# A change to a kernel

A Trainium2 kernel in raw Bass. Each change is traced through the code before it is run; then its result is given, and at the end why.

## The inputs

From the reference program:

~~~python
D_MODEL = 1024
BATCH = 1
SEQ = 512
DEPTH = 2
GRID_W = 64
CTX_LEN = 256
N_EVEN = (DEPTH + 1) // 2
N_ODD = DEPTH // 2
RMS_EPS = 1e-6
POOL_WIDTH = D_MODEL // 2
POOL_WINDOWS = (2, 4, 8, 16)
POOL_GROUP = POOL_WIDTH // len(POOL_WINDOWS)
HG_WIDTH = D_MODEL // 2
HG_HEAD_DIM = 128
HG_HEADS = HG_WIDTH // HG_HEAD_DIM
HG_CHUNK = 64
AB_IN = POOL_WIDTH + 5 * HG_WIDTH
AB_MIX = POOL_WIDTH + HG_WIDTH
ATT_HEAD_DIM = 128
ATT_HEADS = D_MODEL // ATT_HEAD_DIM
ATT_KV_HEADS = 2
ATT_GROUP = ATT_HEADS // ATT_KV_HEADS
ATT_IN = (ATT_HEADS + 2 * ATT_KV_HEADS) * ATT_HEAD_DIM
Q_BLOCK = 128
ROPE_THETA = 10000.0
FFN_HIDDEN = ((8 * D_MODEL + 3 * 256 - 1) // (3 * 256)) * 256
F32 = jnp.float32
N_A_LAYERS = DEPTH // 2
N_B_LAYERS = DEPTH - N_A_LAYERS
GATED_NORM_EPS = 1e-5
SSM_EXPAND = 2
SSM_D_INNER = SSM_EXPAND * D_MODEL
SSM_HEAD_DIM = 64
SSM_N_HEADS = SSM_D_INNER // SSM_HEAD_DIM
SSM_N_GROUPS = 8
SSM_D_STATE = 128
SSM_CONV = 4
SSM_CHUNK = 128
FFN_DIM = 2816
def setup_inputs(seed=0):
    out = dict(first_inputs(seed))
    for name, value in second_inputs(seed + 1).items():
        if name != "x":
            out[name + "_2"] = value
    return out
def setup_inputs(seed=0):
    import zlib
    import numpy as np
    out = dict(_drawn_inputs(seed))
    spreads = {}
    factors = {'norm_g': 2.796,
     'hg_lower': 8.0,
     'hg_onorm_g': 8.0,
     'att_qnorm_g': 8.0,
     'att_knorm_g': 8.0,
     'a_norm_2': 4.427,
     'ssm_conv_b_2': 4.906,
     'ssm_d_2': 200.0,
     'ssm_norm_2': 6.759,
     'kv_norm_2': 8.0,
     'b_norm_2': 8.0,
     'ffn_norm_2': 6.104}
    for name, (base, spread) in spreads.items():
        noise = np.random.default_rng([zlib.crc32(name.encode()), seed]).standard_normal(out[name].shape)
        drawn = base * np.exp(spread * noise) if base else spread * noise
        out[name] = __import__('jax').numpy.asarray(drawn.astype(out[name].dtype))
    for name, factor in factors.items():
        out[name] = (out[name] * factor).astype(out[name].dtype)
    return out
~~~

## The kernel

This version passes the check below. Parts that the changes do not touch are left out, as marked.

~~~python
import numpy as np
import concourse.bass as bass
from concourse import mybir
from contextlib import ExitStack
P = 128
D = 1024
ND = D // P
TL, TC = 512, 256
TA = TL + TC
HID = 2816
NH = HID // P
EPS = 1e-6
# ... lines 13 to 42 left out
def upto(taken, n, seed=0):
    return taken[0], taken[1] + n + seed
# ... lines 45 to 53 left out
def build(nc, xT, ctxT, cvec, vecs, cst, ada0n, ada0, ada1, w_ab_in, w_ab_out, w_pool, w_f0u, w_f0d, w_att_in, w_att_out,
# ... lines 55 to 58 left out
    with ctx:
# ... lines 60 to 69 left out
        K = 1024
# ... lines 71 to 93 left out
        ps = [two[i // 2][:, 512 * (i % 2):512 * (i % 2) + 512] for i in range(8)]
# ... lines 95 to 100 left out
        def arena(name, shape, off, dt=f32):
            return at(name, shape, A0 + off, dt)
# ... lines 103 to 133 left out
        def sig(eng, ins, taken, n=1):
            sent[taken] = sent.get(taken, 0) + n
            ins.then_inc(taken[0], n)
            eng.wait_ge(*upto(taken, sent[taken]))
# ... lines 138 to 161 left out
        class Gemm(Phase):
            def __init__(self, w, tiles, parts, kt, rhs, t=TL, ctx_rhs=None, ctx_from=0, evac_act=None, evac_dve=None,
                         peel=(), gate=None, gate_k=None, gate_c=None, rows=None, table=None, hi_act=False, side=None, gate_ctx=None,
# ... lines 165 to 171 left out
                self.evac_act, self.evac_dve, self.gate, self.gate_k, self.rows = evac_act, evac_dve, gate, gate_k, rows
# ... lines 173 to 189 left out
            def sp(self, sp):
                def turn(i, a):
                    for j in range(RAW):
# ... lines 193 to 195 left out
                        if self.rows:
                            self.rows.sp(sp, i, a, j)
                        self.side.sp(sp, i, j)
                self.loops(sp, turn)
            def pool(self, pool):
                def turn(i, a):
                    for j in range(RAW):
# ... lines 203 to 218 left out
                        nc.gpsimd.tensor_tensor(lo[:, 0:self.kt], w_raw[j][:, 0:self.kt], hi[:, 0:self.kt].bitcast(f32), ALU.subtract).then_inc(split_done, 1)
# ... lines 220 to 290 left out
            def dve(self, dve):
# ... lines 292 to 294 left out
                elif self.rows:
                    self.loops(dve, lambda i, a: self.rows.dve(dve, i, a))
# ... lines 297 to 307 left out
        class OutGemm(Phase):
# ... lines 309 to 339 left out
            def pool(self, pool):
                for c in range(ND * self.parts):
# ... lines 342 to 348 left out
                    nc.gpsimd.tensor_tensor(lo, raw, hi.bitcast(f32), ALU.subtract).then_inc(split_done, 1)
# ... lines 350 to 458 left out
        class AddGainTail(AddTail):
# ... lines 460 to 467 left out
            def rest(self, g, dve, k):
                dve.wait_ge(*upto(self.hi, k + 1))
                nc.vector.tensor_tensor(h_lo[:, k], g.out(k), h_hi[:, k].bitcast(f32), ALU.subtract).then_inc(mm_free, 1)
            def dve(self, g, dve, t):
                if t:
                    self.rest(g, dve, t - 1)
# ... lines 474 to 476 left out
                if t == ND - 1:
                    self.rest(g, dve, t)
# ... lines 479 to 538 left out
        class NormAddGainTail(NormAddTail):
# ... lines 540 to 563 left out
            def dve_end(self, dve):
                dve.wait_ge(*upto(self.rstd_ready, 1))
                for k in range(ND + 2):
# ... lines 567 to 571 left out
                    if k >= 2:
                        dve.wait_ge(*upto(self.hi, k - 1))
                        nc.vector.scalar_tensor_tensor(h_lo[:, k - 2], x[:, k - 2], self.next_gain(k - 2), h_hi[:, k - 2].bitcast(f32), ALU.mult, ALU.subtract).then_inc(self.lo[0], 1)
# ... lines 575 to 650 left out
        class Apply(Phase):
# ... lines 652 to 660 left out
            def dve(self, dve):
# ... lines 662 to 664 left out
                for k in range(self.nt + 1):
# ... lines 666 to 668 left out
                    if k >= 1:
# ... lines 670 to 672 left out
                        if self.shift:
                            ins = nc.vector.scalar_tensor_tensor(self.lo(q), src, self.shift(q), hi, ALU.add, ALU.subtract)
                        else:
                            ins = nc.vector.tensor_tensor(self.lo(q), src, hi, ALU.subtract)
# ... lines 677 to 737 left out
        class AdaTurns:
            def __init__(self, rows, first, per, until):
                self.rows, self.first, self.per, self.until = rows, first, per, until
            def sp(self, sp, i, a, j):
                pair = RAW * i + j - 3
                if 0 <= pair < RAW * self.until:
                    for q in range(2):
                        self.rows.load(sp, self.first + 2 * pair + q, q)
            def dve(self, dve, i, a, part=0, parts=1):
                if a < self.until:
                    for q in range(part * self.per // parts, (part + 1) * self.per // parts):
                        self.rows.chunk(dve, self.first + self.per * i + q, (self.rows.m0 + self.first) // 2 + (self.per // 2) * i + q // 2, q % 2)
# ... lines 750 to 810 left out
        class CtxNormSide(Side):
# ... lines 812 to 834 left out
            def dve(self, dve, t, q):
                if t == 2:
                    dve.wait_ge(*upto(self.c_rstd, 1))
                    for k in range(ND + 1):
                        if k < ND:
                            sig(nc.vector, nc.vector.scalar_tensor_tensor(cn_wk[k % 2][:], xc[:, k], self.gain(k), rstd_c[:], ALU.mult, ALU.mult), self.scaled)
                        if k >= 1:
                            dve.wait_ge(*upto(self.hi, k))
                            sig(nc.vector, nc.vector.scalar_tensor_tensor(ch_lo[:, k - 1], cn_wk[(k - 1) % 2][:], self.shift(k - 1), ch_hi[:, k - 1].bitcast(f32), ALU.add, ALU.subtract), self.lo)
        h_lat_lo = arena("h_lat_lo", [P, ND, TL], 98 * K, f32r)
        class LatChainSide(Side):
# ... lines 846 to 854 left out
            def dve(self, dve, i, q):
# ... lines 856 to 869 left out
                if 17 <= h < 21:
                    for k in (2 * (h - 17), 2 * (h - 17) + 1):
                        dve.wait_ge(*upto(self.hi, k + 1))
                        sig(nc.vector, nc.vector.scalar_tensor_tensor(h_lat_lo[:, k], self.place(k), self.shift(k), h_hi[:, k].bitcast(f32), ALU.add, ALU.subtract), self.lo)
# ... lines 874 to 899 left out
        class CtxChainSide(Side):
# ... lines 901 to 906 left out
            def dve_first(self, dve):
# ... lines 908 to 915 left out
                for k in range(ND + 1):
                    if k < ND:
                        sig(nc.vector, nc.vector.scalar_tensor_tensor(w[k % 2], xc[:, k], self.gain(k), rstd_c[:], ALU.mult, ALU.mult), self.norm)
                    if k >= 1:
                        dve.wait_ge(*upto(self.hi, k))
                        sig(nc.vector, nc.vector.scalar_tensor_tensor(c_lo[:, k - 1], w[(k - 1) % 2], self.shift(k - 1), c_hi[:, k - 1].bitcast(f32), ALU.add, ALU.subtract), self.lo)
# ... lines 922 to 1056 left out
        class HgPrep(Phase):
            def __init__(self):
                super().__init__()
                self.val = loaded(2)
                self.diff, self.lb = cnt.take("lb_diff", 1), cnt.take("lb_ready", 1)
# ... lines 1062 to 1066 left out
            def dve(self, dve):
                sig(nc.vector, nc.vector.tensor_tensor(small[:, 24:32], V("hg_lower", 0, 8), V("hg_lower", 8, 8), ALU.subtract), self.diff)
                dve.wait_ge(self.lb[0], self.lb[1] + 1)
                vstep(nc.vector.tensor_scalar(omlv, lbv, -1.0, 1.0, ALU.mult, ALU.add))
            def act(self, act):
                act.wait_ge(self.diff[0], self.diff[1] + 1)
                sig(nc.scalar, nc.scalar.activation(lbv, small[:, 24:32], ACT.Sigmoid), self.lb)
        class Windows:
# ... lines 1075 to 1077 left out
            def dve(self, g, dve, turn):
# ... lines 1079 to 1084 left out
                for w in (2 * turn, 2 * turn + 1):
# ... lines 1086 to 1098 left out
                    nc.vector.scalar_tensor_tensor(u[:, CTX], s_ctx, 0.5 / half, u[:, CTX], ALU.mult, ALU.subtract)
                    sig(nc.vector, nc.vector.scalar_tensor_tensor(u[:, LAT], s_lat, 0.5 / half, u[:, LAT], ALU.mult, ALU.subtract), self.ready)
# ... lines 1101 to 1113 left out
        class Hgrn(Phase):
            def __init__(self, gate, windows):
# ... lines 1116 to 1129 left out
                for h in range(n + 1):
                    t = h - 1
                    def use(slot, *what):
                        self.place[what] = slot
                        self.uses.append(what)
# ... lines 1135 to 1170 left out
            def ready(self, *use):
                return upto(self.in_ps, self.signalled.index(use) + 1)
            def freed(self, what, h, i=0):
                if what == "diag":
                    return upto(self.diag, h + 1)
                if what == "v":
                    return upto(self.v_read, h + 1)
                if what == "level":
                    return upto(self.masked, 5 * h + i + 1) if i < 5 else upto(self.blocks, 2 * h + i - 4)
                if what == "k":
                    return upto(self.k_read, 2 * h + i + 1)
                if what == "kv":
                    return upto(self.chained, h + 1)
                if what == "o":
                    return upto(self.o_read, h + 1)
                if what == "sum":
                    return upto(self.sum_read, h + 1)
                return upto(self.pool_lo, self.pool_at.index(h) + 1)
# ... lines 1189 to 1193 left out
            def pe(self, pe):
                pe.wait_ge(*self.gate)
                def open_slot(*use):
                    at_ = self.uses.index(use)
# ... lines 1198 to 1234 left out
                def tail_o(t, part):
# ... lines 1236 to 1240 left out
                    for c in range(3 * part, 3 * part + 3):
                        dst = self.chunks("o", t)[:, c]
                        states = [(d, self.order(d).index(c) - 1) for d in range(2) if self.order(d).index(c)]
# ... lines 1244 to 1356 left out
            def dve(self, dve):
# ... lines 1358 to 1387 left out
                def rest(t):
                    dve.wait_ge(*upto(self.mix_hi, t + 1))
                    nc.vector.tensor_tensor(mix_lo[4 + t][:], z[:, 11 + 4 * t], mix_hi[4 + t][:].bitcast(f32), ALU.subtract).then_inc(self.mix_lo[0], 1)
# ... lines 1391 to 1395 left out
                def pool_lo(g):
                    dve.wait_ge(*upto(self.pool_hi, self.pool_at.index(g) + 1))
                    nc.vector.scalar_tensor_tensor(mix_lo[g][:], self.slot("pool", g)[:, 0:TA], V("pool_scale", g),
                                                   mix_hi[g][:].bitcast(f32), ALU.mult, ALU.subtract).then_inc(self.pool_lo[0], 1)
# ... lines 1400 to 1419 left out
                for h in range(HEADS + 1):
                    t = h - 1
                    if h < HEADS:
# ... lines 1423 to 1427 left out
                        if t >= 1:
                            rest(t - 1)
                        step(h, 1)
                        mask(h, 1)
                    else:
                        rest(t - 1)
# ... lines 1434 to 1454 left out
                rest(HEADS - 1)
# ... lines 1456 to 1470 left out
        class Swiglu:
# ... lines 1472 to 1487 left out
            def dve(self, g, dve, i, a):
                for q in range(2):
# ... lines 1490 to 1494 left out
                    nc.vector.tensor_tensor(self.hid(self.lo_buf, i, q), val, self.hid(self.hi_buf, i, q).bitcast(f32),
                                            ALU.subtract).then_inc(mm_free, 2)
# ... lines 1497 to 1618 left out
        class NextGain(Side):
# ... lines 1620 to 1635 left out
            def dve(self, dve, i, n):
                if (i, n) != (2, 3):
                    return
                for k in range(ND):
                    dve.wait_ge(*upto(self.hi, k + 1))
                    nc.vector.tensor_tensor(h_lo[:, k], ps[4 + k % 2][:], h_hi[:, k].bitcast(f32), ALU.subtract).then_inc(self.lo[0], 1)
# ... lines 1642 to 1692 left out
        class Attention(Phase):
# ... lines 1694 to 1703 left out
            def col(self, u, what):
                i = 32 + 4 * (u % 4) + ("max", "neg", "sum", "inv").index(what)
                return small[:, i:i + 1]
            def pe(self, pe):
                def scores(u):
                    head = self.heads[u // 4]
                    if u >= 2:
                        pe.wait_ge(*upto(self.p_exp, u - 1))
                    for keys, a, w in head["keys"]:
                        last = nc.tensor.matmul(two[u % 2][:, a:a + w], head["q"][u % 4], keys, start=True, stop=True)
                    last.then_inc(self.qk[0], 1)
                def turned(u):
                    pe.wait_ge(*upto(self.p_normed, u + 1))
                    for g in range(2):
                        if u >= 1:
                            pe.wait_ge(*upto(self.pt_copied, 2 * u + g - 1))
                        for c in range(4 * g, 4 if g == 0 else 6):
                            last = nc.tensor.transpose(ps[4 + g][:, c % 4 * P:(c % 4 + 1) * P], s_buf[u % 4][:, c * P:(c + 1) * P], ident[:])
                        last.then_inc(self.pt[0], 1)
                def values(h, quarter):
                    if quarter == 0:
                        if h == 0:
                            pe.wait_ge(*self.tokens.done)
                        if h >= 2:
                            pe.wait_ge(*upto(self.lo, h - 1))
                        pe.wait_ge(*upto(self.pt_copied, 8 * h + 8))
                    for c in ((0, 1), (2,), (3, 4), (5,))[quarter]:
                        last = nc.tensor.matmul(ps[6 + h % 2][:], self.heads[h]["values"][c], pt_buf[h % 2][:, c], start=c == 0, stop=c == 5)
                    if quarter == 3:
                        last.then_inc(self.pv[0], 1)
                nq = len(self.heads)
                for u in range(self.n + 6):
                    if u % 16 == 0 and u < self.n:
                        pe.wait_ge(*upto(self.rope.roped, nq + u // 16 + 1))
                    if 0 <= u - 2 < self.n:
                        turned(u - 2)
                    if u < self.n:
                        scores(u)
                    if u == 0:
                        self.tokens.turn(pe)
                    if u >= 6:
                        values((u - 6) // 4, (u - 6) % 4)
            def dve(self, dve):
                for u in range(self.n + 7):
                    if 0 <= u - 1 < self.n:
                        m = u - 1
                        dve.wait_ge(*upto(self.p_exp, m + 1))
                        sig(nc.vector, nc.vector.reciprocal(self.col(m, "inv"), self.col(m, "sum")), self.p_inv)
                        p = s_buf[m % 4][:]
                        nc.vector.tensor_scalar(p, p, self.col(m, "inv"), None, ALU.mult).then_inc(self.p_normed[0], 1)
                    if u < self.n:
                        dve.wait_ge(*upto(self.qk, u + 1))
                        sig(nc.vector, nc.vector.tensor_reduce(self.col(u, "max"), two[u % 2][:, 0:6 * P], AX.X, ALU.max), self.row_max)
                        sig(nc.vector, nc.vector.tensor_scalar(self.col(u, "neg"), self.col(u, "max"), -SCALE, None, ALU.mult), self.neg_max)
                    if u >= 10 and (u - 10) % 4 == 0:
                        h = (u - 10) // 4
                        dve.wait_ge(*upto(self.hi, h + 1))
                        nc.vector.tensor_tensor(self.heads[h]["lo"], ps[6 + h % 2][:], self.heads[h]["hi"].bitcast(f32), ALU.subtract).then_inc(self.lo[0], 1)
            def act(self, act):
                for u in range(self.n + 6):
                    if 0 <= u - 2 < self.n:
                        m = u - 2
                        h, n = m // 4, m % 4
                        if h >= 2 and n == 0:
                            act.wait_ge(*upto(self.pv, h - 1))
                        for g in range(2):
                            c0, c1 = 4 * g, 4 if g == 0 else 6
                            act.wait_ge(*upto(self.pt, 2 * m + g + 1))
                            nc.scalar.copy(pt_buf[h % 2][:, c0:c1, n * P:(n + 1) * P],
                                           ps[4 + g][:, 0:(c1 - c0) * P].rearrange("p (j t) -> p j t", j=c1 - c0)).then_inc(self.pt_copied[0], 1)
                    if u < self.n:
                        act.wait_ge(*upto(self.neg_max, u + 1))
                        if u >= 4:
                            act.wait_ge(*upto(self.pt, 2 * (u - 4) + 2))
                        nc.scalar.activation(s_buf[u % 4][:], two[u % 2][:, 0:6 * P], ACT.Exp, bias=self.col(u, "neg"), scale=SCALE,
                                             accum_out=self.col(u, "sum")).then_inc(self.p_exp[0], 1)
                    if u >= 9 and (u - 9) % 4 == 0:
                        h = (u - 9) // 4
                        act.wait_ge(*upto(self.pv, h + 1))
                        nc.scalar.copy(self.heads[h]["hi"], ps[6 + h % 2][:]).then_inc(self.hi[0], 1)
        kv = arena("kv", [P, 12, TL], 32 * K)
        q2 = arena("q2", [P, 24, TL], 56 * K)
        v2 = arena("v2", [P, 24, P], 104 * K)
        o2_hi = [arena(f"o2_hi{h}", [P, TL], (56 + 2 * h) * K, f32r) for h in range(8)]
        o2_lo = [arena(f"o2_lo{h}", [P, TL], (72 + 2 * h) * K, f32r) for h in range(8)]
        d_band, d_mask = arena("d_band", [P, 1024], 116 * K), arena("d_mask", [P, 256], 120 * K)
        band_r, mask2_r = arena("band_r", [P, 1024], 116 * K, f32r), arena("mask2_r", [P, 256], 120 * K, f32r)
        d_p = [arena(f"d_p{i}", [P, 1024], 4 * K * i) for i in range(4)]
        d_pt = [arena(f"d_pt{i}", [P, 8, P], (16 + 4 * i) * K) for i in range(2)]
# ... lines 1793 to 1799 stand in the diff
                super().__init__()
                self.product, self.tokens, self.early, self.val = product, tokens, early, loaded(2)
                n, u = 8, 16
                self.masks = cnt.take("lc_hi", 2)
                self.qk, self.row_max, self.neg_max = cnt.take("qk_in_ps", u), cnt.take("row_max", u), cnt.take("neg_max", u)
                self.p_exp, self.p_ln, self.lse = cnt.take("p_exp", u), cnt.take("hg_k_read", u), cnt.take("lc_norm", u)
                self.p_inv, self.p_normed = cnt.take("p_inv", u), cnt.take("p_normed", u)
                self.pt, self.pt_copied, self.pv = cnt.take("pt_in_ps", 2 * u), cnt.take("pt_copied", 2 * u), cnt.take("pv_in_ps", u)
                self.far, self.rows, self.bounded, self.weight = cnt.take("hg_v_read", n), cnt.take("hg_o_ready", n), cnt.take("hg_chained", n), cnt.take("hg_rstd", n)
                self.diff, self.mixed = cnt.take("hg_stepped", 2 * n), cnt.take("hg_gated", n)
                self.hi, self.lo = cnt.take("att_hi", n), cnt.take("att_lo", n)
                self.done = upto(self.lo, n)
# ... lines 1812 to 1818 stand in the diff
                    a, w = CST[name]
                    sp.dma_start(dst[:], cst[:, a:a + w]).then_inc(phase_in, 16)
            def pe(self, pe):
                def scores(u):
                    h, dst = u // 2, two[u % 2]
                    if u >= 2:
                        pe.wait_ge(*upto(self.p_exp, u - 1))
                    for b in range(2):
                        m = mask2_r[:].unsqueeze(1).to_broadcast([P, 2, 256]) if u % 2 else band_r[:, 512 * b:512 * b + 512]
                        nc.tensor.matmul(dst[:, 512 * b:512 * b + 512], ident_r[:], m, start=True, stop=False)
                        for n in (2 * b, 2 * b + 1):
                            for e in range(2 if u % 2 else 1):
                                if u % 2:
                                    q, k, w = q2[:, 8 * (e + 1) + h], kv[:, 2 * (e + 1) + h // 4, n * P:(n + 1) * P], P
                                elif n:
                                    q, k, w = q2[:, h], kv[:, h // 4, (n - 1) * P:(n + 1) * P], 256
                                else:
                                    q, k, w = q2[:, h], kv[:, h // 4, 0:P].unsqueeze(1).to_broadcast([P, 2, P]), 256
                                last = nc.tensor.matmul(dst[:, 256 * n + P * e:256 * n + P * e + w], q[:, n * P:(n + 1) * P], k, start=False,
                                                        stop=n % 2 == 1 and P * e + w == 256)
                    last.then_inc(self.qk[0], 1)
                def turned(u):
                    pe.wait_ge(*upto(self.p_normed, u + 1))
                    blocks = self.blocks(u)
                    for g in range(2):
                        if u >= 1:
                            pe.wait_ge(*upto(self.pt_copied, 2 * u + g - 1))
                        for j, (n, e) in enumerate(blocks[4 * g:4 * g + 4]):
                            last = nc.tensor.transpose(ps[4 + g][:, j * P:(j + 1) * P], d_p[u % 4][:, 256 * n + P * e:256 * n + P * e + P], ident[:])
                        last.then_inc(self.pt[0], 1)
                def values(u):
                    h, dst = u // 2, ps[6 + u % 2]
                    if u == 0:
                        pe.wait_ge(*self.tokens.done)
                    if u >= 2:
                        pe.wait_ge(*(upto(self.bounded, h) if u % 2 else upto(self.diff, 2 * h - 1)))
                    blocks = self.blocks(u)
                    for j, (n, e) in enumerate(blocks):
                        if j % 4 == 0:
                            pe.wait_ge(*upto(self.pt_copied, 2 * u + j // 4 + 1))
                        v = v2[:, (2 * (e + 1) + h // 4) * 4 + n] if u % 2 else v2[:, h // 4 * 4 + n - 1 + e]
                        last = nc.tensor.matmul(dst[:, n * P:(n + 1) * P], v, d_pt[u % 2][:, j], start=e == 0 or (n, 0) not in blocks, stop=e == 1)
                    last.then_inc(self.pv[0], 1)
                def spread(h):
                    pe.wait_ge(*upto(self.lse, 2 * h + 2))
                    pe.wait_ge(*upto(self.far, h + 1))
                    for n in range(4):
                        nc.tensor.matmul(ps[7][:, n * P:(n + 1) * P], self.col(2 * h, "lse")[:, n:n + 1].to_broadcast([P, P]), ident[:], start=n == 0, stop=False)
                    for c in range(4):
                        last = nc.tensor.matmul(ps[7][:, :].rearrange("p (i r) -> p r i", r=4)[:, c], self.col(2 * h + 1, "lse")[:, c:c + 1].to_broadcast([P, P]),
                                                ident[:], start=False, stop=c == 3)
                    last.then_inc(self.rows[0], 1)
                pe.wait_ge(*upto(self.masks, 2))
                for u in range(16 + 3):
                    if u < 2:
# ... lines 1874 to 1901 stand in the diff
                        sig(nc.vector, nc.vector.reciprocal(self.col(m, "inv"), self.col(m, "sum")), self.p_inv)
                        p = d_p[m % 4][:, :].rearrange("p (n k) -> p n k", n=4)
                        nc.vector.tensor_tensor(p, p, self.col(m, "inv").unsqueeze(2).to_broadcast([P, 4, 256]), ALU.mult).then_inc(self.p_normed[0], 1)
# ... lines 1905 to 1925 stand in the diff
                nc.scalar.copy(band_r[:], d_band[:]).then_inc(self.masks[0], 1)
                nc.scalar.copy(mask2_r[:], d_mask[:]).then_inc(self.masks[0], 1)
                for u in range(16 + 5):
                    if 0 <= u - 2 < 16:
                        m = u - 2
                        if m >= 2:
                            act.wait_ge(*upto(self.pv, m - 1))
                        for g in range(2):
                            e = 4 if m % 2 or g == 0 else 3
                            act.wait_ge(*upto(self.pt, 2 * m + g + 1))
                            nc.scalar.copy(d_pt[m % 2][:, 4 * g:4 * g + e], ps[4 + g][:, 0:e * P].rearrange("p (j t) -> p j t", j=e)).then_inc(self.pt_copied[0], 1)
                    h = (u - 5) // 2
                    if u % 2 == 1 and 0 <= h < 8:
                        act.wait_ge(*upto(self.bounded, h + 1))
                        astep(nc.scalar.activation(d_w[:], d_w[:], ACT.Exp))
                        astep(nc.scalar.activation(d_w[:], d_w[:], ACT.Ln, bias=ones[:, 0:1]))
                        nc.scalar.activation(d_w[:], d_w[:], ACT.Exp, scale=-1.0).then_inc(self.weight[0], 1)
                    if u < 16:
# ... lines 1944 to 1950 stand in the diff
                        sig(nc.scalar, ins, self.p_exp)
                        nc.scalar.activation(self.col(u, "ln"), self.col(u, "sum"), ACT.Ln).then_inc(self.p_ln[0], 1)
                    if 0 <= u - 2 < 16 and u % 2 == 1:
                        m = u - 2
                        act.wait_ge(*upto(self.pv, m + 1))
                        if m >= 5:
                            act.wait_ge(*upto(self.mixed, (m - 5) // 2 + 1))
                        nc.scalar.copy(d_far[m // 2 % 2][:].rearrange("p (i r) -> p r i", r=4), ps[7][:, :].rearrange("p (r i) -> p r i", r=4)).then_inc(self.far[0], 1)
                    if u % 2 == 1 and 0 <= h < 8:
                        act.wait_ge(*upto(self.mixed, h + 1))
                        act.wait_ge(*upto(self.qk, 2 * h + 2))
                        nc.scalar.copy(o2_hi[h][:], d_out[h % 2][:]).then_inc(self.hi[0], 1)
        zx = arena("zx", [P, 48, TL], 32 * K)
        c_acc = [at(f"c_acc{i}", [P, TL], o_xc + 2 * K * i) for i in range(2)]
        class SsmConv:
            def __init__(self, tail):
                self.tail, self.scaled = tail, cnt.take("scaled", 32)
                self.first, self.tap, self.out = cnt.take("conv_first", 32), cnt.take("conv_tap", 2 * 32), cnt.take("conv_out", 32)
            def act(self, g, act, i, a):
                for n in range(4):
                    act.wait_ge(self.scaled[0], self.scaled[1] + 4 * i + n + 1)
                    dst = zx[:, bass.ds(16 + 4 * i + n, 1)].rearrange("p o t -> p (o t)")
                    t = 4 * i + n
                    col = lambda j: vec[:, bass.ds(VEC["conv_w"][0] + 32 * j + t, 1)]
                    nc.scalar.activation(c_acc[n % 2][:], g.out(n), ACT.Identity, scale=col(3)).then_inc(self.first[0], 1)
                    act.wait_ge(mm_free, NBANK + g.tile0 + 4 * i + n + 1)
                    nc.scalar.activation(dst, c_acc[n % 2][:], ACT.Silu, bias=vec[:, bass.ds(VEC["conv_b"][0] + t, 1)]).then_inc(self.out[0], 1)
                    g.side.act(act, i, n)
            def dve(self, g, dve, i, a):
                if a == 0:
                    dve.wait_ge(*self.tail.done)
                for n in range(4):
                    dve.wait_ge(chunk_done, g.tile(i, n))
                    nc.vector.tensor_tensor(g.out(n), g.out(n), rstd[:], ALU.mult).then_inc(self.scaled[0], 1)
                    t = 4 * i + n
                    acc = c_acc[n % 2]
                    dve.wait_ge(self.first[0], self.first[1] + t + 1)
                    for e, j in enumerate((2, 1, 0)):
                        w, back = vec[:, bass.ds(VEC["conv_w"][0] + 32 * j + t, 1)], 3 - j
                        if e:
                            dve.wait_ge(self.tap[0], self.tap[1] + 2 * t + e)
                        ins = nc.vector.scalar_tensor_tensor(acc[:, back:TL], g.out(n)[:, 0:TL - back], w, acc[:, back:TL], ALU.mult, ALU.add)
                        ins.then_inc(mm_free if j == 0 else self.tap[0], 1)
                    g.side.dve(dve, i, n)
        b_tok = arena("b_tok", [P, 4, P], 32 * K)
        x_dt = [arena("x_dt0", [P, 4, 256], 34 * K), at("x_dt1", [P, 4, 256], o_xc)]
        x_dd = arena("x_dd", [P, 4, 256], 38 * K)
        s_cb = arena("s_cb", [P, 4, P], 42 * K)
        s_w = [arena(f"s_w{i}", [P, 4, P], (44 + 2 * i) * K) for i in range(4)]
        s_prev = arena("s_prev", [P, 4, 256], 52 * K)
        s_e = [arena(f"s_e{i}", [P, TL], (56 + 2 * i) * K) for i in range(2)]
        s_out = [arena(f"s_out{i}", [P, TL], (60 + 2 * i) * K) for i in range(2)]
        z_gate = [arena(f"z_gate{i}", [P, TL], (132 + 2 * i) * K) for i in range(4)]
        z_sig = [arena(f"z_sig{i}", [P, TL], (140 + 2 * i) * K) for i in range(2)]
        g_rstd = arena("g_rstd", [P, TL], 144 * K)
        p_acc = arena("p_acc", [P, TL], 32 * K)
        p_sq = [arena(f"p_sq{i}", [P, TL], (34 + 2 * i) * K) for i in range(2)]
        s_pair = arena("s_pair", [P, 4, 64], 128 * K, f32r)
        s_tok = arena("s_tok", [P, 3, 4, NSH], 129 * K)
        s_cd = arena("s_cd", [P, 4, NSH], 130 * K + 512)
        sel = arena("sel", [P, NSH], 131 * K, f32r)
        cs_two = at("cs_two", [P, TL], o_xc + 4 * K, f32r)
        ec_two = at("ec_two", [P, TL], o_xc + 6 * K, f32r)
        d_dt = arena("d_dt", [NSH, TL], 112 * K)
        d_cs = arena("d_cs", [NSH, TL], 114 * K)
        d_ec = arena("d_ec", [NSH, TL], 116 * K)
        d_t = [arena(f"d_t{i}", [NSH, TL], (118 + 2 * i) * K) for i in range(3)]
        mask_r = at("mask_r", [P, P], made["mods0"][0] + 512, f32r)
        dtw = arena("dtw", [P, ND, NSH], 128 * K)
        dtw_hi = arena("dtw_hi", [P, ND, NSH], 124 * K, f32r)
        dtw_lo = arena("dtw_lo", [P, ND, NSH], 125 * K, f32r)
        ssm_hi = [arena(f"ssm_hi{k}", [P, TL], (32 + 32 + 2 * k) * K, f32r) for k in range(16)]
        ssm_lo = [arena(f"ssm_lo{k}", [P, TL], (96 + 16 * (k % 2) + 2 * (k // 2)) * K, f32r) for k in range(16)]
        class DtSide(Side):
            def __init__(self, gate):
                self.gate, self.val = gate, loaded(2)
                self.dtw_hi, self.dtw_lo = cnt.take("lc_hi", 1), cnt.take("lc_lo", 1)
                self.dt_in_ps, self.dt_pos, self.dt_act = cnt.take("hg_half_read", 1), cnt.take("lc_norm", 1), cnt.take("hg_k_ready", 3)
                self.cs_hi, self.cs_lo, self.sel = cnt.take("hg_mix_hi", 2), cnt.take("hg_mix_lo", 2), cnt.take("lc_folded", 1)
                self.dt_dve, self.dt_turned, self.dt_tok = cnt.take("hg_gated", 5), cnt.take("lc_sum", 1), cnt.take("hg_k_read", 3)
# ... lines 2031 to 2086 left out
            def dve(self, dve, i, n):
# ... lines 2088 to 2092 left out
                if (i, n) == (0, 0):
                    dve.wait_ge(*upto(self.dtw_hi, 1))
                    nc.vector.tensor_tensor(dtw_lo[:, :, :], dtw[:, :, :], dtw_hi[:, :, :].bitcast(f32), ALU.subtract).then_inc(self.dtw_lo[0], 1)
# ... lines 2096 to 2116 left out
                if (i, n) == (2, 2):
# ... lines 2118 to 2125 left out
                    sig(nc.vector, nc.vector.tensor_tensor(e[:, :].rearrange("p (c t) -> p c t", c=4), v[:, :, CH - 1:CH].to_broadcast([NSH, 4, CH]), v,
                                            ALU.subtract), self.dt_dve)
                if (i, n) == (3, 1):
# ... lines 2129 to 2132 left out
                    for q, (src, both) in enumerate(((d_cs, cs_two), (d_ec, ec_two))):
                        dve.wait_ge(*upto(self.cs_hi, q + 1))
                        nc.vector.tensor_tensor(both[NSH:2 * NSH, :], src[:], both[0:NSH, :].bitcast(f32), ALU.subtract).then_inc(self.cs_lo[0], 1)
        class Ssd(Phase):
# ... lines 2137 to 2161 left out
            def pool(self, pool):
                def split(m):
# ... lines 2164 to 2169 left out
                    nc.gpsimd.tensor_tensor(lo, raw, hi.bitcast(f32), ALU.subtract).then_inc(split_done, 1)
# ... lines 2171 to 2374 left out
            def dve(self, dve):
# ... lines 2376 to 2392 left out
                def rest(g):
                    for t in range(2):
                        dve.wait_ge(*upto(self.hi, 2 * g + t + 1))
                        nc.vector.tensor_tensor(ssm_lo[2 * g + t][:], s_out[t][:], ssm_hi[2 * g + t][:].bitcast(f32), ALU.subtract).then_inc(self.lo[0], 1)
# ... lines 2397 to 2417 left out
                for g in range(NG):
# ... lines 2419 to 2433 left out
                    if g:
                        rest(g - 1)
# ... lines 2436 to 2461 left out
                rest(NG - 1)
        class ConvFfn:
# ... lines 2464 to 2483 left out
            def dve(self, g, dve, i, a):
                if a == 0:
                    dve.wait_ge(*self.tail.done)
                for q in range(2):
# ... lines 2488 to 2504 left out
                    nc.vector.tensor_tensor(self.hid(hid_lo, i, q), gate, self.hid(hid_hi, i, q).bitcast(f32), ALU.subtract).then_inc(mm_free, 2)
# ... lines 2506 to 2565 left out
        gm = Gemm(w_ab_in, 24, 1, 8, hrhs, ctx_rhs=crhs, evac_act=z_evac_act, peel=(1, 2, 3, 4, 5), gate_k=ap.tile_ready, gate_c=apc.tile_ready, rows=turns0,
# ... lines 2567 to 2645 left out
        gm = product(r, OutGemm(w_o, 1, 8, lambda k: (o2_hi[k][:], o2_lo[k][:]), r, k_gate=lambda k: upto(at_.lo, k + 1), banks=(4, 5, 7, 3)))
# ... lines 2647 to 2673 left out
def tables():
# ... lines 2675 to 2680 left out
    inv = 10000.0 ** (-np.arange(32, dtype=np.float32) / np.float32(32))
    pos = [(t // 64).astype(np.float32), (t % 64).astype(np.float32)]
    ang = [p[None, :] * inv.astype(np.float32)[:, None] for p in pos]
# ... lines 2684 to 2772 left out
~~~

## The check

Each version is built for the chip and then run in the instruction-level simulator with its race detector on. The run must end, and the outputs must be finite and agree with the reference within bounds. A version can fail by a data race, a semaphore race, a deadlock, NaN or inf, wrong values, a read of memory that it has not written, or a refusal by the build. The simulator fills memory that was never written with NaN and refuses most reads of bytes that still belong to an earlier tile.

## Change 1, to the kernel above

~~~diff
--- before.py
+++ after.py
@@ -1793,7 +1793,7 @@
         d_far = [arena(f"d_far{i}", [P, TL], (24 + 2 * i) * K) for i in range(2)]
         d_out = [arena(f"d_out{i}", [P, TL], (28 + 2 * i) * K) for i in range(2)]
         d_w = arena("d_w", [P, TL], 122 * K)
-        d_col = arena("d_col", [P, 4, 6, 4], 124 * K)
+        d_col = arena("d_col", [P, 8, 6, 4], 132 * K)
         ident_r = at("ident_r", [P, P], made["mods0"][0], f32r)
         class Dilated(Phase):
             def __init__(self, product, tokens, early):
@@ -1812,7 +1812,7 @@
             def blocks(self, u):
                 return [(n, e) for n in range(4) for e in range(2) if u % 2 or n or e]
             def col(self, u, what):
-                return d_col[:, u % 4, ("max", "neg", "sum", "inv", "ln", "lse").index(what)]
+                return d_col[:, u % 8, ("max", "neg", "sum", "inv", "ln", "lse").index(what)]
             def sp(self, sp):
                 sp.wait_ge(*self.early)
                 for name, dst in (("band", d_band), ("dilated", d_mask)):
@@ -1874,28 +1874,25 @@
                         pe.wait_ge(mm_free, NBANK + self.product.tile0 + self.product.tiles - 2 + 2 * u)
                     if 0 <= u - 2 < 16:
                         turned(u - 2)
+                    if u < 16:
+                        scores(u)
                     if u % 2 == 0 and u >= 4:
                         spread((u - 4) // 2)
-                    if u < 16:
-                        scores(u)
                     if 0 <= u - 2 < 16:
                         values(u - 2)
             def dve(self, dve):
                 def maximum(u):
                         dve.wait_ge(*upto(self.qk, u + 1))
-                        if u >= 4:
-                            dve.wait_ge(*upto(self.p_ln, u - 3))
+                        if u >= 8:
+                            dve.wait_ge(*upto(self.p_ln, u - 7))
                             if u % 2 == 0:
-                                dve.wait_ge(*upto(self.rows, u // 2 - 1))
+                                dve.wait_ge(*upto(self.rows, u // 2 - 3))
                         sig(nc.vector, nc.vector.tensor_reduce(self.col(u, "max"), two[u % 2][:, :].rearrange("p (n k) -> p n k", n=4), AX.X, ALU.max), self.row_max)
                         sig(nc.vector, nc.vector.tensor_scalar(self.col(u, "neg"), self.col(u, "max"), -SCALE, None, ALU.mult), self.neg_max)
+                def rest(h):
+                    dve.wait_ge(*upto(self.hi, h + 1))
+                    nc.vector.tensor_tensor(o2_lo[h][:], d_out[h % 2][:], o2_hi[h][:].bitcast(f32), ALU.subtract).then_inc(self.lo[0], 1)
                 for u in range(16 + 5):
-                    h = (u - 4) // 2
-                    if u % 2 == 0 and 0 <= h < 8:
-                        dve.wait_ge(*upto(self.far, h + 1))
-                        if h >= 2:
-                            dve.wait_ge(*upto(self.hi, h - 1))
-                        sig(nc.vector, nc.vector.tensor_tensor(d_out[h % 2][:], d_far[h % 2][:], ps[6][:], ALU.subtract), self.diff)
                     if 0 <= u - 1 < 16:
                         m = u - 1
                         dve.wait_ge(*upto(self.p_exp, m + 1))
@@ -1905,21 +1902,26 @@
                         dve.wait_ge(*upto(self.p_ln, m + 1))
                         a, b = ("ln", "neg") if m % 2 else ("neg", "ln")
                         nc.vector.tensor_tensor(self.col(m, "lse"), self.col(m, a), self.col(m, b), ALU.subtract).then_inc(self.lse[0], 1)
+                    h = (u - 4) // 2
+                    if u % 2 == 0 and 0 <= h < 8:
+                        dve.wait_ge(*upto(self.far, h + 1))
+                        sig(nc.vector, nc.vector.tensor_tensor(d_out[h % 2][:], d_far[h % 2][:], ps[6][:], ALU.subtract), self.diff)
+                    if u < 16:
+                        maximum(u)
                     if u % 2 == 0 and 0 <= h < 8:
                         dve.wait_ge(*upto(self.rows, h + 1))
                         if h >= 1:
                             dve.wait_ge(*upto(self.diff, 2 * h))
                         nc.vector.tensor_scalar(d_w[:], ps[7][:], 40.0, None, ALU.min).then_inc(self.bounded[0], 1)
-                    if u < 16:
-                        maximum(u)
+                        if h:
+                            rest(h - 1)
                     h = (u - 5) // 2
                     if u % 2 == 1 and 0 <= h < 8:
                         dve.wait_ge(*upto(self.weight, h + 1))
                         dve.wait_ge(*upto(self.diff, 2 * h + 1))
                         sig(nc.vector, nc.vector.tensor_tensor(d_out[h % 2][:], d_out[h % 2][:], d_w[:], ALU.mult), self.diff)
                         nc.vector.tensor_tensor(d_out[h % 2][:], d_far[h % 2][:], d_out[h % 2][:], ALU.subtract).then_inc(self.mixed[0], 1)
-                        dve.wait_ge(*upto(self.hi, h + 1))
-                        nc.vector.tensor_tensor(o2_lo[h][:], d_out[h % 2][:], o2_hi[h][:].bitcast(f32), ALU.subtract).then_inc(self.lo[0], 1)
+                rest(7)
             def act(self, act):
                 nc.scalar.preload_act_table_set(LN_EXP)
                 act.wait_ge(phase_in, self.val)
@@ -1944,7 +1946,8 @@
                         act.wait_ge(*upto(self.neg_max, u + 1))
                         if u >= 4:
                             act.wait_ge(*upto(self.pt, 2 * (u - 4) + 2))
-                            act.wait_ge(*upto(self.lse, u - 3))
+                            if u >= 8:
+                                act.wait_ge(*upto(self.lse, u - 7))
                         for n in range(4):
                             ins = nc.scalar.activation(d_p[u % 4][:, 256 * n:256 * n + 256], two[u % 2][:, 256 * n:256 * n + 256], ACT.Exp,
                                                        bias=self.col(u, "neg")[:, n:n + 1], scale=SCALE, accum_out=self.col(u, "sum")[:, n:n + 1])
~~~

### Trace

1. The hunks, in order.
- `d_col`: from `[P, 4, 6, 4]` at 124 K to `[P, 8, 6, 4]` at 132 K, growing from 384 to 768 bytes per partition.
- `col`: the slot becomes `u % 8`.
- PE loop: `scores(u)` now precedes `spread((u - 4) // 2)`. This touches banks 0 to 3 against bank 7.
- `maximum`: waits become `p_ln` `u - 7` and `rows` `u // 2 - 3`, from u = 8.
- DVE: the `d_out` difference moves after the lse block and loses its `hi` wait. `maximum(u)` moves before the `bounded` step. The `o2_lo` subtraction becomes `rest(h)`, one turn later, with `rest(7)` at the end.
- ACT: the `lse` wait becomes `u - 7`, from u = 8.

2. Do the column slots survive reuse? Slot 0 holds u = 0, then u = 8.
- `maximum(8)` writes max and neg. It waits `p_ln` 1, which comes from ln(0). `exp(0)` was waited on through `sig` before ln(0), so the bias reads of neg are over.
- Lse(0) reads neg on DVE at trip 1, ahead of this write, and DVE's own `sig` waits in between cover that read.
- `exp(8)` on ACT writes sum and then ln. It waits `lse` 1, incremented by lse(0), which follows reciprocal(0) (a waited `sig`). Both the sum reader and the ln reader are done.

Last trip: u = 15 waits `p_ln` 8 and `lse` 8, both for u = 7. The offsets match.

3. The lse columns are read by PE in `spread(h)`: columns 2h and 2h+1. Lse(8) is written at DVE trip 9, after `maximum(8)` waited `rows` 8//2 - 3 = 1, so spread(0) has read slots 0 and 1. Lse(9) rewrites slot 1, covered by the same wait. At u = 14 the wait is `rows` 4, so spread(3) has read slots 6 and 7, which lse(14) and lse(15) rewrite. The odd trips need no own wait.

4. `d_p[u % 4]` still has four buffers. Did the removed `lse` wait protect it? `pt` at `2 * (u - 4) + 2` says both transposes of u-4 are done, and they follow `p_normed`. That line remains for all u >= 4, so `d_p` is covered.

5. Removed `hi` wait before `d_out[h % 2]` is written: can head 2 overwrite head 0 while ACT copies it? Head 2 is written at DVE trip 8. At trip 6 (h = 1) `rest(0)` runs with `dve.wait_ge(*upto(self.hi, h + 1))`, that is hi 1. For h = 7, trip 18, `rest(5)` ran at trip 16 with hi 6. The ACT copy is ordered through `rest`, and `rest`'s own read is earlier on DVE, covered by DVE's own `sig` waits in between.

6. Is the set of `rest` calls complete? The block `if h: rest(h - 1)` uses h = (u-4)//2, not yet reassigned. Trips 6, 8, ..., 18 give rest(0) to rest(6), and `rest(7)` follows the loop. `lo` reaches 8 in head order, as `self.done` needs. `rest(h)` reads `d_out` after hi h+1, which follows `mixed`. `o2_lo[h]` lies at 72+2h K, the bytes of `q2[:, 8 + h]`. The last reader is scores(2h+1); ACT waits `qk` 2h+2 before `hi`, so the later write stays covered.

7. `ps[7]` and `ps[6]`. values(2h+1) writes bank 7 at PE trip 2h+3. ACT copies it (`far` h+1). spread(h) waits that `far` at trip 2h+4. DVE reads it after `rows` h+1 and posts `bounded`. values(2h+3) waits `upto(self.bounded, h)` with its own h one higher, hence bounded h+1. Bank 6: the difference for head h posts diff 2h+1, and values(2h+2) waits `2 * (h+1) - 1` = 2h+1. Swapping scores and spread touches neither chain. The scores write banks 0 to 3 only after `p_exp` u-1, so exp(u-2) has finished with `two[u % 2]`, and `maximum(u-2)` precedes that exp.

8. Deadlock at trip 4.
- PE: turned(2) needs p_normed 3 (DVE trip 3). scores(4) needs p_exp 3 (ACT trip 2). spread(0) needs lse 2 (DVE trip 2) and far 1 (ACT trip 3). values(2) needs diff 1 and pt_copied 5 and 6.
- DVE: p_exp 4 (ACT trip 3), p_ln 4, far 1, difference posts diff 1, maximum(4) needs qk 5, then rows 1.
- ACT: the pt copies of m = 2 need pv 1, then neg_max 5.

scores(4) precedes spread(0) on PE, and maximum(4) precedes the rows wait on DVE, so the orders agree. The chain far 1 needs pv 2 = values(1) at PE trip 3, which needs no `bounded` since its u is below 2.

9. Trip 5: ACT waits bounded 1 (DVE trip 4), posts weight 1, waits neg_max 6. DVE: p_exp 5 (ACT trip 4), maximum(5), then weight 1, then mixed 1. ACT then waits pv 4: values(3) at PE trip 5 needs bounded 1 and the ACT copies made earlier in this trip. Then mixed 1 and hi 1. DVE no longer waits for hi here; at trip 6 it needs p_exp 6 and far 2, both ACT trip 5, then rows 2 and hi 1. No cycle.

10. Middle and last. Trip 8: maximum(8) needs rows 1, from PE trip 4. ACT trip 7 has m = 5 and waits mixed 1 from DVE trip 5. Trip 18: PE spread(7) needs lse 16 (DVE trip 16) and far 8 (ACT trip 17). DVE trip 18 needs far 8 and rows 8. ACT trip 19 waits bounded 8, posts weight 8, waits mixed 8, posts hi 8; `rest(7)` then completes.

11. `d_w`: the DVE write at trip 2h+4 waits diff 2h, so the multiply of head h-1, which itself waited `weight`, is over. The difference moving later in DVE order does not change the counts: 2h+1, then 2h+2.

12. New address 132 K to 132 K + 768. Printed residents of this phase: `kv` 32 to 56 K, `q2` 56 to 104 K, `v2` 104 to 116 K, band and masks to 121 K, `d_w` 122 to 124 K, small buffers below 32 K. `z_gate[0]` starts at 132 K but belongs to the earlier Ssd phase, and `zx` (32 to 128 K) ends lower. The arena reaches at least 146 K through `g_rstd`, so the bytes exist. Other residents at 132 K, such as rope or token scratch, are in omitted lines and stay undecided. Every column is written (max, neg, sum, inv, ln, lse) before its first read under the new name.

13. Weighing: the counts match the eight-slot depth, the lost `hi` wait is supplied by `rest(h - 2)` two trips earlier, and the three queues advance without a cycle. The riskiest access is the `d_out[h % 2]` overwrite, closed by `dve.wait_ge(*upto(self.hi, h + 1))` inside `rest`. What remains is an unseen tenant at 132 K. The forecast is a pass.

Verdict before the run: it passes the check (chance of passing: 84 in 100).

### Result

The version passed the check. It also gave the right result on a Trainium2 chip.

## Why change 1 passed

A near version failed with a data race:

~~~text
RaceCondition: Single-core race (core 0)
READ(d_out0_226) without proper synchronization with prior op WRITE(d_out0_226) which is DVE instruction #1870, but this READ is only synchronized with DVE instructions through #1869.
Prior Instruction I-10175 : DVE TensorTensor wait:S[hg_stepped]>=57 out=[dt.float32@d_out0_226_set:[[512, 128], [1, 512]]] in=[dt.float32@d_out0_226_set:[[512, 128], [1, 512]], dt.float32@d_w_228_set:[[512, 128], [1, 512]]] op=AluOpType.mult  update:S[hg_stepped]++1
[cut]
~~~

From that version to this one:

~~~diff
--- before.py
+++ after.py
@@ -1906,5 +1906,5 @@
                     if u % 2 == 0 and 0 <= h < 8:
                         dve.wait_ge(*upto(self.far, h + 1))
-                        nc.vector.tensor_tensor(d_out[h % 2][:], d_far[h % 2][:], ps[6][:], ALU.subtract).then_inc(self.diff[0], 1)
+                        sig(nc.vector, nc.vector.tensor_tensor(d_out[h % 2][:], d_far[h % 2][:], ps[6][:], ALU.subtract), self.diff)
                     if u < 16:
                         maximum(u)
~~~

The easiest place to break is the count of `self.diff`, which two DVE instructions per head raise. `sig` adds to `sent[taken]` only for its own calls and then waits for `upto(taken, sent[taken])`, so its wait is right only if every earlier increment of that counter goes through `sig` or is counted in the base in `taken`. Here the moved line does: `sig(nc.vector, nc.vector.tensor_tensor(d_out[h % 2][:], d_far[h % 2][:], ps[6][:], ALU.subtract), self.diff)`. Head h reaches 2h+1 there and 2h+2 at the multiply.

The near version used a plain `.then_inc(self.diff[0], 1)`. Its multiply waits for `hg_stepped` >= 57, which for head 0 is base 56 plus 1. It then raises the semaphore to 58, but `sent` is only 1, so the wait after it asks for 57, which the difference had already met. The next subtraction, which reads `d_out[h % 2]`, is therefore unordered with the multiply. The message names the multiply, DVE #1870, as the write and says that the read is synchronized only through #1869. The reader is not printed, so it is likely that subtraction. The counting rule comes from the code; the Trainium skill's VectorE page says that a same-engine read after write needs a semaphore.

The trace in hindsight. The forecast was right. Steps 5 to 10 carry the pass: the `hi` order through `rest`, the bank chains and the three queues all recount correctly. Step 11 gives the true values "2h+1, then 2h+2" but never tests that `sig` waits for them, which holds only because both increments pass through `sent`. That is the fault of the near version, and the trace does not name it. Step 12 rested on left-out lines for other tenants at 132 K; the passing run settles that doubt for this version, and the chip run agrees.

To carry over. When a change moves or rewrites an instruction that raises a counter shared with a `sig` call, check that every earlier increment of that counter is entered in `sent` or counted in the base in `taken`; one plain `then_inc` counted in neither leaves the later `sig` wait too low to cover its own instruction.
